# A change to a kernel

A Trainium2 kernel in Tile for eight cores. Each change is traced through the code before it is run; then its result is given, and at the end why.

## The inputs

From the reference program:

~~~python
D_MODEL = 1024
BATCH = 1
SEQ = 256
DEPTH = 1
CHUNK = 64
N_META = 16
ATT_HEADS = 8
HEAD_DIM = 64
ATT_WIDTH = ATT_HEADS * HEAD_DIM
Q_BLOCK = 128
SSM_WIDTH = D_MODEL // 2
SSM_GROUP = 16
SSM_GROUPS = SSM_WIDTH // SSM_GROUP
SSM_STATE = 64
N_EXPERTS = 32
TOP_K = 4
D_EXPERT = D_MODEL
SWIGLU_LIMIT = 7.0
SWIGLU_ALPHA = 1.702
LN_EPS = 1e-5
DEEPNORM_ALPHA = (2.0 * DEPTH) ** 0.25
DEEPNORM_BETA = (8.0 * DEPTH) ** -0.25
Q_OFF = 0
K_OFF = Q_OFF + ATT_WIDTH
V_OFF = K_OFF + ATT_WIDTH
F_OFF = V_OFF + ATT_WIDTH
U_OFF = F_OFF + ATT_HEADS
GA_OFF = U_OFF + SSM_WIDTH
GB_OFF = GA_OFF + D_MODEL
IN_COLS = GB_OFF + D_MODEL
kernel_name = "hybrid_fox_s5_moe_deepnorm"
~~~

## The kernel

This version passes the check below. Parts that the changes do not touch are left out, as marked.

~~~python
import math
import concourse.bass as bass
import concourse.tile as tile
from concourse import mybir
BF = mybir.dt.bfloat16
F32 = mybir.dt.float32
ALU = mybir.AluOpType
ACT = mybir.ActivationFunctionType
AX = mybir.AxisListType
G = [list(range(8))]
CORES = ("core_a", "core_b", "hbm")
EPS = 1e-5
ALPHA = 2.0 ** 0.25
LIM = 7.0
SWA = 1.702
NEG = -1.0e30
MAGIC = 12582912.0
TWO_PI = 6.283185
T = 272
NM = 16
NX = 256
CAP = 64
LIMIT = 212 * 1024 - 4256
Q_OFF, K_OFF, V_OFF, F_OFF, U_OFF, GA_OFF, GB_OFF = 0, 512, 1024, 1536, 1544, 2056, 3080
SYNC = mybir.DependencyInfo(mybir.DependencyClass.Sync, mybir.DependencyReason.DATA)
def input_shard_spec():
    s1 = {n: (None, CORES, None, None) for n in
          ("w_gate", "w_up", "w_down", "ssm_b_re", "ssm_b_im", "ssm_c_re", "ssm_c_im")}
    s2 = {n: (None, CORES, None) for n in
          ("b_gate", "b_up", "ssm_a_re", "ssm_a_im", "ssm_d", "w_o")}
    s3 = {n: (None, CORES) for n in ("b_f", "ssm_log_dt")}
    s4 = {n: (None, None, CORES) for n in ("w_up_a", "w_up_b")}
    return {**s1, **s2, **s3, **s4}
def kernel(tc, ins, outs):
    nc = tc.nc
    V, S, P, TE = nc.vector, nc.scalar, nc.gpsimd, nc.tensor
    out = outs[0]
    def bc(ap, shape):
        return ap.to_broadcast(shape)
    sbp = tc.alloc_tile_pool(name="sb", bufs=1)
    placed = []
    class Region:
        def __init__(self, t0, t1):
            self.t = (t0, t1)
        def tile(self, shape, dt, name, t=None, **_):
            t0, t1 = t or self.t
            n = 1
            for d in shape[1:]:
                n *= d
            size = -(-n * (2 if dt == BF else 4) // 32) * 32
            off = 0
            for o, z, a, b in sorted(placed):
                if a <= t1 and t0 <= b and o < off + size and off < o + z:
                    off = o + z
            placed.append((off, size, t0, t1))
            assert off + size <= LIMIT, (name, off, size)
            return sbp.tile(shape, dt, name=name, offset=off)
    cp = Region(0, 14)
    cq = Region(5, 14)
    mx = Region(0, 4)
    ep = Region(6, 14)
    wsub = {"w_gate0": (0, 7), "w_up0": (0, 7), "w_gate1": (0, 8), "w_up1": (0, 8), "w_gate2": (0, 9), "w_up2": (0, 9),
            "w_gate3": (0, 10), "w_up3": (5, 10), "w_down0": (5, 11), "w_down1": (5, 11), "w_down2": (8, 12),
            "w_down3": (8, 12)}
    wplace = {}
    for n, t in wsub.items():
        size = 16384
        off = 0
        for o, z, a, b in sorted(placed):
            if a <= t[1] and t[0] <= b and o < off + size and off < o + z:
                off = o + z
        placed.append((off, size, *t))
        wplace[n] = off
    def wtile(n):
        return sbp.tile([128, 8, 1024], BF, name=n, offset=wplace[n])
    pp = tc.alloc_tile_pool(name="ps", bufs=3, space=bass.MemoryType.PSUM)
    pp2 = tc.alloc_tile_pool(name="ps2", bufs=2, space=bass.MemoryType.PSUM)
    def ps(shape, dt=F32, name="ps"):
        return pp.tile(shape, dt, name=name, tag="ps")
    def ps2(shape, dt=F32, name="ps2"):
        return pp2.tile(shape, dt, name=name, tag="ps2")
# ... lines 82 to 85 left out
    ya_all = cp.tile([128, 4, NX], BF, name="ya_all", t=(0, 3))
    yb_all = cp.tile([128, 4, NX], BF, name="yb_all", t=(0, 3))
    rcv = cp.tile([128, 2, 1024], BF, name="rcv", t=(0, 5))
    xg = cp.tile([128, 2, 1024], BF, name="xg")
    cg = cp.tile([128, 2, 4], F32, name="cg")
    mixer_cc = tc.collective(replica_groups=G, sems=5,
                             shared_outs=[ya_all[:], yb_all[:], rcv[:], xg[:], cg[:]])
    cc = mixer_cc.__enter__()
    def send(k, dst, src, **pat):
        inc = cc.remote_dma_broadcast_einops(dst, src, remote_sem=cc.sems[k], **pat)
        cc.wait_inc(cc.sems[k], inc, acquire=[dst])
    hist = []
    DEPTH = 4
    wt = {}
    def chunk(n, c, h=None):
        nm, e = n[:-1], int(n[-1])
        if (nm, e) not in wt:
            wt[nm, e] = wtile(n)
        src = ins[nm][0, e].rearrange("(j p) f -> p j f", p=128)
        cs_, fs = (slice(c, c + 1), slice(0, 1024)) if h is None else (slice(c, c + 2), slice(512 * h, 512 * h + 512))
        d = nc.sync.dma_start(out=wt[nm, e][:, cs_, fs], in_=src[:, cs_, fs])
        if len(hist) >= DEPTH:
            tc.add_manual_dep(d.ins, hist[-DEPTH].ins.name, SYNC, reason="bound the loads in flight")
        hist.append(d)
    def stream(*names):
        for n in names:
            for c in range(8):
                chunk(n, c)
                yield
    st0 = stream("w_gate0", "w_up0", "w_gate1", "w_up1", "w_gate2", "w_up2", "w_gate3")
    xt = [mx.tile([128, 1024], BF, name=f"xt{i}", t=(0, 0)) for i in range(2)]
    mt = mx.tile([NM, 1024], BF, name="mt", t=(0, 0))
    lnv = mx.tile([16, 128], BF, name="lnv", t=(0, 0))
    vrow = cp.tile([80, 128], BF, name="vrow", t=(0, 0))
    bgl = mx.tile([128, 4], BF, name="bgl", t=(0, 2))
    win = mx.tile([128, 8, 513], BF, name="win", t=(0, 3))
    wi = ins["w_in"][0].rearrange("(j p) n -> p j n", p=128)
    def load_win(*parts):
        for (o, off, n) in parts:
            nc.sync.dma_start(out=win[:, :, o:o + n], in_=wi[:, :, bass.ds(pid * n + off, n)])
# ... lines 126 to 132 left out
    sd = mx.tile([64, 1], BF, name="sd", t=(0, 0))
    bf_t = mx.tile([65, 1], BF, name="bf_t")
    sb = mx.tile([128, 2, 2, 16], BF, name="sb", t=(0, 0))
    sc = mx.tile([64, 2, 64], BF, name="sc", t=(0, 0))
    next(st0)
    load_win((64, F_OFF, 1))
    nc.sync.dma_start(out=bf_t[64:65, :], in_=ins["b_f"][:, :])
    for ri, n in enumerate(("ssm_b_re", "ssm_b_im")):
        nc.sync.dma_start(out=sb[:, :, ri, :], in_=ins[n][0].rearrange("(i h) q c -> (h q) i c", i=2))
    load_win((65, Q_OFF, 64), (129, K_OFF, 64))
    load_win((193, V_OFF, 64))
    load_win((257, GA_OFF, 128))
    wo = mx.tile([128, 1024], BF, name="wo", t=(0, 4))
    xo = cp.tile([32, 1024], BF, name="xo", t=(0, 4))
    wr = cp.tile([128, 8, 32], BF, name="wr", t=(0, 5))
    br = cp.tile([1, 32], BF, name="br", t=(0, 5))
    wua = mx.tile([128, 4, 128], BF, name="wua", t=(0, 3))
    wub = mx.tile([128, 4, 128], BF, name="wub", t=(0, 3))
    wglu = mx.tile([128, 4, 512], BF, name="wglu", t=(0, 2))
    lnrow = {}
    onesb = cp.tile([128, 128], BF, name="onesb")
    lnone = cp.tile([97, 1024], BF, name="lnone", t=(0, 5))
    def rows(*names):
        for n, t in names:
            i = 32 * len(lnrow)
            row = lnone[i:i + 1]
            src = ins[n][0:1, :] if len(ins[n].shape) == 2 else ins[n].rearrange("(o d) -> o d", o=1)
            nc.sync.dma_start(out=row, in_=src)
            next(st0)
            lnrow[n] = (row, onesb[i:i + 1, :32], t)
    def spread(n):
        one, ones, t = lnrow[n]
        row = cp.tile([32, 1024], BF, name=n, t=t)
        for h in range(2):
            hs = slice(512 * h, 512 * h + 512)
            p_ = ps([32, 512], F32, name="ps_row")
            TE.matmul(p_[:], lhsT=ones, rhs=one[:, hs], start=True, stop=True)
            S.copy(row[:, hs], p_[:])
        lnrow[n] = row
    load_win((385, GB_OFF, 128))
# ... lines 173 to 175 left out
        for _ in range(3):
# ... lines 177 to 189 left out
    for _ in range(34):
        next(st0)
    idb = cp.tile([128, 128], BF, name="idb")
    mhalf = cp.tile([128, 1], F32, name="mhalf")
    dumt = mx.tile([1, 2], F32, name="dumt")
    hpi = mx.tile([128, 1], F32, name="hpi")
    hm = mx.tile([128, 8], F32, name="hm", t=(0, 0))
    cmask = mx.tile([128, 128], BF, name="cmask", t=(0, 2))
    tri = cp.tile([128, 128], BF, name="tri")
    onesf = cp.tile([128, 128], F32, name="onesf")
    eq4 = cp.tile([4, 128], BF, name="eq4")
    emf = cp.tile([128, 2, 32], F32, name="emf", t=(0, 2))
    ti = mx.tile([128, T], F32, name="ti", t=(0, 0))
    iot = cp.tile([128, CAP], F32, name="iot")
    spar = mx.tile([128, 2, 3], BF, name="spar", t=(0, 0))
    V.memset(idb[:], 0.0)
    V.memset(dumt[:], 0.0)
    V.memset(mhalf[:], -0.5)
# ... lines 208 to 216 left out
    V.memset(emf[:], 0.0)
    P.affine_select(out=idb[:], in_=idb[:], compare_op=ALU.not_equal, fill=1.0, base=0,
                    pattern=[[-1, 128]], channel_multiplier=1)
    P.dma_start(out=spar[:, :, 0], in_=ins["ssm_a_re"][0].rearrange("(i h) q -> (h q) i", i=2))
# ... lines 221 to 226 left out
    warm = mx.tile([128, 512], BF, name="warm", t=(0, 4))
    V.memset(warm[:], 0.0)
    def keep_warm(n, rhs=None):
        w_ = pp.tile([128, 512], F32, name="ps_w", tag="ps")
        for _ in range(n):
            TE.matmul(w_[:], lhsT=idb[:], rhs=warm[:] if rhs is None else rhs, start=True, stop=True)
    def preload(func):
        return S.activation(out=dumt[:, 1:2], in_=dumt[:, 0:1], func=func)
    preload(ACT.Exp)
    def rstd(ve, n, name, pool):
        rs = pool.tile([128, 1], F32, name=f"rs_{name}")
        P.tensor_tensor(out=rs[:n], in0=ve[:n], in1=mhalf[:n], op=ALU.pow)
        return rs
    def ln_stats(srcs, n, name, pool):
        st = pool.tile([128, 2, 6], F32, name=f"st_{name}")
        for i in range(2):
            V.bn_stats(out=st[:n, i, :], in_=srcs[i])
        mv = pool.tile([128, 2], F32, name=f"mv_{name}")
        V.bn_aggr(out=mv[:n, :], in_=st[:n])
        ve = pool.tile([128, 1], F32, name=f"ve_{name}")
        V.tensor_scalar(out=ve[:n], in0=mv[:n, 1:2], scalar1=EPS, scalar2=None, op0=ALU.add)
        return mv, rstd(ve, n, name, pool)
    def halves(t):
        return [t[:, 0:512], t[:, 512:1024]]
    def neg_mean_rs(mean, rs, n, name, pool):
        nm = pool.tile([128, 1], F32, name=f"nm_{name}")
        V.scalar_tensor_tensor(out=nm[:n], in0=mean, scalar=-1.0, in1=rs[:n], op0=ALU.mult, op1=ALU.mult)
        return nm
    xh = [mx.tile([128, 1024], BF, name=f"xh{i}", t=(0, 0)) for i in range(3)]
    mjunk = xh[2][:NM]
    msum = mx.tile([NM, 2], F32, name="msum")
    mneg = mx.tile([NM, 1], F32, name="mneg")
    mve = mx.tile([128, 1], F32, name="mve")
    mnm = mx.tile([NM, 1], F32, name="mnm")
    def ln_begin(srcs, name):
        st = mx.tile([128, 2, 6], F32, name=f"st_{name}")
        mv = mx.tile([128, 2], F32, name=f"mv_{name}")
        ve = mx.tile([128, 1], F32, name=f"ve_{name}")
        for i in range(2):
            V.bn_stats(out=st[:, i, :], in_=srcs[i])
        V.bn_aggr(out=mv[:], in_=st[:])
        V.tensor_scalar(out=ve[:], in0=mv[:, 1:2], scalar1=EPS, scalar2=None, op0=ALU.add)
        return mv, ve
    def normalise(i):
        mv, rs = lst[i]
        V.tensor_scalar(out=xh[i][:], in0=xt[i][:], scalar1=mv[:, 0:1], scalar2=rs[:], op0=ALU.subtract, op1=ALU.mult)
    keep_warm(13)
    S.activation(out=mjunk, in_=mt[:], func=ACT.Copy, accum_out=msum[:, 0:1])
    mv0, ve0 = ln_begin(halves(xt[0]), "in0")
    lst = [(mv0, rstd(ve0, 128, "in0", mx))]
    V.tensor_scalar(out=mneg[:], in0=msum[:, 0:1], scalar1=-1.0 / 1024, scalar2=None, op0=ALU.mult)
    S.activation(out=mjunk, in_=mt[:], func=ACT.Square, bias=mneg[:], accum_out=msum[:, 1:2])
    mv1_, ve1_ = ln_begin(halves(xt[1]), "in1")
    lst.append((mv1_, rstd(ve1_, 128, "in1", mx)))
    sp32 = mx.tile([128, 2, 3], F32, name="sp32")
    are, aim = sp32[:, :, 0], sp32[:, :, 1]
    dt_ = mx.tile([128, 2], F32, name="dt_")
    adt = mx.tile([128, 2], F32, name="adt")
    mag = mx.tile([128, 2], F32, name="mag")
    trn = mx.tile([128, 2], F32, name="trn")
    kk = mx.tile([128, 2], F32, name="kk")
    trna = mx.tile([128, 2], F32, name="trna")
    c1 = mx.tile([128, 2, 2], F32, name="c1")
    den = mx.tile([128, 2], F32, name="den")
    tA = mx.tile([128, 2, 2], F32, name="tA")
    V.tensor_copy(sp32[:], spar[:])
    S.activation(out=dt_[:], in_=sp32[:, :, 2], func=ACT.Exp)
    V.tensor_scalar(out=mve[:NM], in0=msum[:, 1:2], scalar1=1.0 / 1024, scalar2=EPS, op0=ALU.mult, op1=ALU.add)
    mrs = rstd(mve, NM, "meta", mx)
    V.tensor_tensor(out=adt[:], in0=are, in1=dt_[:], op=ALU.mult)
    S.activation(out=mag[:], in_=adt[:], func=ACT.Exp)
    normalise(0)
    V.scalar_tensor_tensor(out=trn[:], in0=aim, scalar=1.0 / (2 * math.pi), in1=dt_[:], op0=ALU.mult, op1=ALU.mult)
    V.tensor_scalar(out=kk[:], in0=trn[:], scalar1=MAGIC, scalar2=None, op0=ALU.add)
    normalise(1)
    V.tensor_scalar(out=xh[2][:NM], in0=mt[:], scalar1=mneg[:], scalar2=mrs[:NM], op0=ALU.add, op1=ALU.mult)
    V.tensor_scalar(out=kk[:], in0=kk[:], scalar1=-MAGIC, scalar2=None, op0=ALU.add)
    V.tensor_tensor(out=trn[:], in0=trn[:], in1=kk[:], op=ALU.subtract)
    preload(ACT.Sin)
    S.activation(out=trna[:], in_=trn[:], func=ACT.Abs)
    S.activation(out=c1[:, 0], in_=trna[:], func=ACT.Sin, scale=-TWO_PI, bias=hpi[:])
    S.activation(out=c1[:, 1], in_=trn[:], func=ACT.Sin, scale=TWO_PI)
    fr = slice(64, 65)
    nbf = mx.tile([65, 1], F32, name="nbf")
# ... lines 311 to 313 left out
    lnc = mx.tile([128, 16], F32, name="lnc")
    hT = [mx.tile([128, T], BF, name=f"hT{j}", t=(0, 3)) for j in range(8)]
# ... lines 316 to 325 left out
        V.tensor_scalar(out=hT[j][:], in0=tpx[0][:, j, :T], scalar1=lnc[:, j:j + 1], scalar2=lnc[:, 8 + j:9 + j],
                        op0=ALU.mult, op1=ALU.add)
        S.activation(out=hT[4 + j][:], in_=tpx[1][:, j, :T], func=ACT.Identity, scale=lnc[:, 4 + j:5 + j],
                     bias=lnc[:, 12 + j:13 + j])
    ph = mx.tile([128, 2, T], F32, name="ph", t=(0, 0))
    phr = mx.tile([128, 2, T], F32, name="phr", t=(0, 0))
    cs = mx.tile([128, 2, 2, T], F32, name="cs", t=(0, 2))
# ... lines 333 to 345 left out
    lb = mx.tile([128, 2, 2], F32, name="lb")
    tB = mx.tile([128, 2, 2], F32, name="tB")
    co = mx.tile([128, 2, 2], F32, name="co")
    bb = mx.tile([128, 2, 2, 16], F32, name="bb", t=(0, 0))
    m1 = mx.tile([128, 2, 2, 16], F32, name="m1", t=(0, 0))
    m2 = mx.tile([128, 2, 2, 16], F32, name="m2", t=(0, 0))
    bbl = mx.tile([128, 2, 2, 64], BF, name="bbl", t=(0, 0))
    V.tensor_tensor(out=tA[:, 0], in0=are, in1=are, op=ALU.mult)
    V.tensor_tensor(out=tA[:, 1], in0=aim, in1=aim, op=ALU.mult)
    V.tensor_tensor(out=den[:], in0=tA[:, 0], in1=tA[:, 1], op=ALU.add)
    V.reciprocal(den[:], den[:])
    V.tensor_tensor(out=lb[:], in0=c1[:], in1=bc(mag[:].unsqueeze(1), [128, 2, 2]), op=ALU.mult)
    V.tensor_scalar(out=lb[:, 0], in0=lb[:, 0], scalar1=-1.0, scalar2=None, op0=ALU.add)
    V.tensor_tensor(out=lb[:], in0=lb[:], in1=bc(den[:].unsqueeze(1), [128, 2, 2]), op=ALU.mult)
    V.tensor_tensor(out=tA[:], in0=lb[:], in1=bc(are.unsqueeze(1), [128, 2, 2]), op=ALU.mult)
    V.tensor_tensor(out=tB[:], in0=lb[:], in1=bc(aim.unsqueeze(1), [128, 2, 2]), op=ALU.mult)
    V.tensor_tensor(out=co[:, 0], in0=tA[:, 0], in1=tB[:, 1], op=ALU.add)
    V.tensor_tensor(out=co[:, 1], in0=tA[:, 1], in1=tB[:, 0], op=ALU.subtract)
    V.tensor_tensor(out=m1[:], in0=sb[:], in1=bc(co[:, 0].unsqueeze(2).unsqueeze(3), [128, 2, 2, 16]), op=ALU.mult)
    V.tensor_tensor(out=m2[:], in0=sb[:], in1=bc(co[:, 1].unsqueeze(2).unsqueeze(3), [128, 2, 2, 16]), op=ALU.mult)
    V.tensor_tensor(out=bb[:, :, 0], in0=m1[:, :, 0], in1=m2[:, :, 1], op=ALU.subtract)
    V.tensor_tensor(out=bb[:, :, 1], in0=m1[:, :, 1], in1=m2[:, :, 0], op=ALU.add)
    for i in range(2):
        V.tensor_tensor(out=bbl[:, i].rearrange("p r (g c) -> p r g c", g=4),
                        in0=bc(bb[:, i].unsqueeze(2), [128, 2, 4, 16]),
                        in1=bc(hm[:, 4 * i:4 * i + 4].unsqueeze(1).unsqueeze(3), [128, 2, 4, 16]), op=ALU.mult)
    gmask = mx.tile([64, 4], F32, name="gmask", t=(0, 0))
    V.tensor_reduce(out=gmask[:], in_=idb[:64, :64].rearrange("p (g c) -> p g c", g=4), axis=AX.X, op=ALU.add)
    def proj(c0, m, t0, t1, name):
        p_ = ps([128, 512], F32, name=name)
        for j in range(8):
            TE.matmul(p_[:m, :t1 - t0], lhsT=win[:, j, c0:c0 + m], rhs=hT[j][:, t0:t1], start=(j == 0), stop=(j == 7))
        return p_
    uT = mx.tile([64, T], BF, name="uT")
    f1 = mx.tile([65, T], F32, name="f1", t=(1, 2))
    ncum = mx.tile([65, T], F32, name="ncum", t=(1, 2))
    qT = mx.tile([64, NX], BF, name="qT")
    kT = mx.tile([64, T], BF, name="kT")
    vt = mx.tile([128, 3, 64], BF, name="vt")
    bbT = mx.tile([64, 2, 2, 128], BF, name="bbT")
    uf = proj(0, 65, 0, T, "ps_uf")
    S.copy(uT[:], uf[:64, :T])
    tp = pp.tile([64, 4, 128], BF, name="tp_bb", tag="r2p", bufs=1)
# ... lines 389 to 392 left out
    S.activation(out=phr[:], in_=ph[:], func=ACT.Abs)
    S.activation(out=cs[:, 1], in_=ph[:], func=ACT.Sin, scale=TWO_PI)
    S.activation(out=cs[:, 0], in_=phr[:], func=ACT.Sin, scale=-TWO_PI, bias=hpi[:])
    csb = mx.tile([128, 2, 2, T], BF, name="csb", t=(0, 2))
# ... lines 397 to 404 left out
    S.activation(out=f1[fr], in_=uf[fr, :T], func=ACT.Softplus, scale=-1.0, bias=nbf[fr])
    V.tensor_scalar(out=qT[:], in0=pq[:64, :NX], scalar1=0.125, scalar2=None, op0=ALU.mult)
    preload(ACT.Exp)
    S.copy(kT[:], pk[:64, :T])
    def log_f_sum():
        V.tensor_tensor_scan(out=ncum[fr], data0=bc(onesf[fr, 0:1], [1, T]), data1=f1[fr], initial=0.0, op0=ALU.mult,
                             op1=ALU.add)
    rab = "p (r a b) -> p r a b"
    arb = "p (a r b) -> p r a b"
    pr = [mx.tile([128, T], BF, name=f"pr{qi}", t=(2, 2)) for qi in range(2)]
    rsum = [mx.tile([128, 1], F32, name=f"rsum{qi}") for qi in range(2)]
    nmx = [mx.tile([128, 1], F32, name=f"nmx{qi}") for qi in range(2)]
    pT = mx.tile([128, 3, NX], BF, name="pT", t=(2, 2))
    def row_max(qi):
        ext = 144 + 128 * qi
        V.tensor_reduce(out=nmx[qi][:], in_=sco[qi][:, :ext], axis=AX.X, op=ALU.max, negate=True)
        S.activation(out=pr[qi][:, :ext], in_=sco[qi][:, :ext], func=ACT.Exp, bias=nmx[qi][:], accum_out=rsum[qi][:])
    def row_scale(qi):
        ext = 144 + 128 * qi
        V.reciprocal(rsum[qi][:], rsum[qi][:])
        V.tensor_scalar(out=pr[qi][:, :ext], in0=pr[qi][:, :ext], scalar1=rsum[qi][:], scalar2=None, op0=ALU.mult)
    t1 = [mx.tile([128, 2, T], F32, name=f"t1{i}", t=(2, 2)) for i in range(2)]
    t2 = [mx.tile([128, 2, T], F32, name=f"t2{i}", t=(2, 2)) for i in range(2)]
    z = [mx.tile([128, 2, T], BF, name=f"z{i}", t=(2, 2)) for i in range(2)]
    zz = [mx.tile([128, 2, 2, T], BF, name=f"zz{i}", t=(2, 2)) for i in range(2)]
    def rotate_in(i):
        V.tensor_tensor(out=t1[i][:], in0=bus[i][:, :, :T], in1=bc(cs[:, 0, i, :].unsqueeze(1), [128, 2, T]), op=ALU.mult)
        V.tensor_tensor(out=t2[i][:], in0=bus[i][:, :, :T], in1=bc(cs[:, 1, i, :].unsqueeze(1), [128, 2, T]), op=ALU.mult)
        P.tensor_tensor(out=t1[i][:, 1], in0=t1[i][:, 1], in1=t2[i][:, 0], op=ALU.subtract)
        V.tensor_tensor(out=t1[i][:, 0], in0=t1[i][:, 0], in1=t2[i][:, 1], op=ALU.add)
    def scan(i, ri):
        V.tensor_tensor_scan(out=z[i][:, ri], data0=bc(mag[:, i:i + 1], [128, T]), data1=t1[i][:, ri], initial=0.0,
                             op0=ALU.mult, op1=ALU.add)
    def rotate_out(i):
        for k in range(2):
            V.tensor_tensor(out=zz[i][:, k], in0=z[i][:], in1=bc(csb[:, k, i, :].unsqueeze(1), [128, 2, T]), op=ALU.mult)
# ... lines 441 to 451 left out
    pv = pp.tile([128, 3, 64], F32, name="ps_v", tag="r2p", bufs=1)
# ... lines 453 to 457 left out
    cbl = mx.tile([64, 2, 2, 2, 64], BF, name="cbl", t=(0, 0))
# ... lines 459 to 461 left out
    ddiag = mx.tile([64, 64], BF, name="ddiag")
    sd32 = mx.tile([64, 1], F32, name="sd32")
# ... lines 464 to 466 left out
    cT = mx.tile([128, 2, 3, 64], BF, name="cT")
# ... lines 468 to 483 left out
    def gate(c0, nm):
        p_ = proj(c0, 128, NM, T, "ps_" + nm)
        t_ = mx.tile([128, NX], F32, name="th_" + nm, t=(1, 4))
        S.activation(out=t_[:].rearrange(arb, r=8, a=2), in_=p_[:, :NX].rearrange(rab, r=8, a=2), func=ACT.Tanh, scale=0.5)
        th.append(t_)
# ... lines 489 to 491 left out
    pya = pp.tile([128, 512], F32, name="ps_ya", tag="r2p", bufs=1)
# ... lines 493 to 505 left out
    wgp = mx.tile([128, 4, 4, 128], BF, name="wgp", t=(1, 3))
# ... lines 507 to 509 left out
    yaT = mx.tile([64, NX], BF, name="yaT", t=(2, 3))
# ... lines 511 to 518 left out
    ybT = mx.tile([64, NX], BF, name="ybT", t=(2, 3))
    S.activation(out=ybT[:].rearrange(arb, r=8, a=2), in_=py[:64, :NX].rearrange(rab, r=8, a=2), func=ACT.Gelu_apprx_tanh)
    send(1, yb_all[:], ybT[:], repeat="R (a b) f -> S (R b) a f", sizes=dict(a=4))
    vcol = cp.tile([128, 80], F32, name="vcol")
# ... lines 523 to 527 left out
    bgh = mx.tile([128, 4], F32, name="bgh")
    V.tensor_scalar(out=bgh[:], in0=bgl[:], scalar1=0.5, scalar2=None, op0=ALU.mult)
    ah = cp.tile([32, 1024], F32, name="ah", t=(1, 4))
    mvo, rso = ln_stats(halves(xo), 32, "own", mx)
    em = cp.tile([128, 2, 32], BF, name="em")
# ... lines 533 to 536 left out
    tsel = cp.tile([128, 32], F32, name="tsel", t=(0, 4))
    V.tensor_reduce(out=tsel[:], in_=idb[:].rearrange("p (q t) -> p t q", q=4), axis=AX.X, op=ALU.add)
    blk = cp.tile([128, 128], F32, name="blk")
    epsr = cp.tile([1, 2], F32, name="epsr")
    V.memset(epsr[:, 0:1], 0.0)
    V.memset(epsr[:, 1:2], EPS)
    V.tensor_scalar(out=ah[:], in0=xo[:], scalar1=mvo[:32, 0:1], scalar2=rso[:32], op0=ALU.subtract, op1=ALU.mult)
    for h in range(2):
        hs = slice(512 * h, 512 * h + 512)
        P.tensor_tensor(out=ah[:, hs], in0=ah[:, hs], in1=lnrow["ln_in_g"][:, hs], op=ALU.mult)
        P.tensor_tensor(out=ah[:, hs], in0=ah[:, hs], in1=lnrow["ln_in_b"][:, hs], op=ALU.add)
    idf = cp.tile([32, 32], F32, name="idf")
    V.tensor_copy(idf[:], idb[:32, :32])
    idfa = cp.tile([32, 32], F32, name="idfa")
    V.tensor_scalar(out=idfa[:], in0=idf[:], scalar1=ALPHA, scalar2=None, op0=ALU.mult)
    wrg = cp.tile([128, 8, 32], F32, name="wrg", t=(1, 6))
    V.tensor_tensor(out=wrg[:], in0=wr[:], in1=bc(vcol[:, 0:8].unsqueeze(2), [128, 8, 32]), op=ALU.mult)
    ln1bb = cp.tile([128, 8], BF, name="ln1bb", t=(0, 5))
    V.tensor_copy(ln1bb[:], vcol[:, 8:16])
    pa = pp.tile([128, 512], F32, name="ps_a", tag="r2p", bufs=1)
    for k in range(4):
        TE.matmul(pa[:, :NX], lhsT=wua[:, k, :], rhs=ya_all[:, k, :], start=(k == 0), stop=(k == 3))
    ma = mx.tile([128, NX], F32, name="ma", t=(3, 4))
    mbt = mx.tile([128, NX], F32, name="mbt", t=(3, 4))
    mrg = mx.tile([128, NX], BF, name="mrg", t=(3, 4))
    V.scalar_tensor_tensor(out=ma[:], in0=th[0][:], scalar=1.0, in1=pa[:, :NX], op0=ALU.add, op1=ALU.mult)
    yb2 = mx.tile([128, 4, NX], BF, name="yb2", t=(3, 3))
    for m in range(4):
# ... lines 565 to 567 left out
        tg = mx.tile([128, NX], BF, name=f"tg{m}", t=(3, 3))
        S.activation(out=tg[:], in_=p_[:, :NX], func=ACT.Tanh, scale=0.5, bias=bgh[:, m:m + 1])
        V.scalar_tensor_tensor(out=yb2[:, m, :], in0=tg[:], scalar=1.0, in1=yb_all[:, m, :], op0=ALU.add, op1=ALU.mult)
    pb = ps([128, 512], F32, name="ps_b")
# ... lines 572 to 575 left out
    bdn = cp.tile([32, 1024], BF, name="bdn", t=(4, 8))
    nc.sync.dma_start(out=bdn[:], in_=ins["b_down"][0])
    next(st0)
    l2row = cp.tile([4, 2, 256], BF, name="l2row", t=(4, 8))
# ... lines 580 to 583 left out
    part = mx.tile([128, 2, 1024], BF, name="part", t=(4, 5))
    for a in range(2):
        for h in range(2):
            p_ = ps([128, 512], F32, name="ps_o")
            TE.matmul(p_[:], lhsT=mrg[:, 128 * a:128 * a + 128],
                      rhs=wo[:, 512 * h:512 * h + 512], start=True, stop=True)
            if h == 0:
                V.tensor_scalar(out=part[:, a, :512], in0=p_[:], scalar1=0.25, scalar2=None, op0=ALU.mult)
            else:
                S.activation(out=part[:, a, 512:], in_=p_[:], func=ACT.Copy, scale=0.25)
    P.affine_select(out=tri[:], in_=tri[:], compare_op=ALU.is_ge, fill=1.0, base=0,
                    pattern=[[-1, 128]], channel_multiplier=1)
# ... lines 596 to 602 left out
    for h in range(2):
        TE.matmul(r1p[h][:], lhsT=idfa[:], rhs=ah[:, 512 * h:512 * h + 512], start=True, stop=False)
    send(2, rcv[:], part[:], rearrange="R (S b) a f -> S (R b) a f", sizes=dict(b=16))
    pc_ = ps([32, 32], F32, name="ps_c")
    for j in range(8):
        TE.matmul(pc_[:], lhsT=bc(ln1bb[:, j:j + 1], [128, 32]), rhs=wr[:, j, :], start=(j == 0), stop=False)
    TE.matmul(pc_[:], lhsT=onesb[:1, :32], rhs=br[:], start=False, stop=True)
    crow = cp.tile([32, 32], F32, name="crow", t=(0, 6))
    V.tensor_copy(crow[:], pc_[:])
    for h in range(2):
        for a in range(2):
            TE.matmul(r1p[h][:], lhsT=em[:, a, :], rhs=rcv[:, a, 512 * h:512 * h + 512], start=False, stop=(a == 1))
    mv1, rs1 = ln_stats([r1p[0][:], r1p[1][:]], 32, "ln1", cq)
    nm1_ = neg_mean_rs(mv1[:32, 0:1], rs1, 32, "ln1", cq)
    xn = [cq.tile([32, 512], F32, name=f"xn{h}", t=(5, 8)) for h in range(2)]
    xnb = cq.tile([32, 1024], BF, name="xnb", t=(5, 6))
    V.tensor_scalar(out=xn[0][:], in0=r1p[0][:], scalar1=mv1[:32, 0:1], scalar2=rs1[:32], op0=ALU.subtract, op1=ALU.mult)
    S.activation(out=xn[1][:], in_=r1p[1][:], func=ACT.Identity, scale=rs1[:32], bias=nm1_[:32])
    V.tensor_copy(xnb[:, :512], xn[0][:])
    S.copy(xnb[:, 512:], xn[1][:])
    send(3, xg[:], xnb[:], repeat="R (a b) f -> S (R b) a f", sizes=dict(a=2))
    for _ in stream("w_up3", "w_down0", "w_down1"):
        pass
# ... lines 626 to 629 left out
    xnT = cq.tile([128, 8, 32], F32, name="xnT", t=(5, 6))
# ... lines 631 to 634 left out
    lg = cq.tile([32, 32], F32, name="lg")
    V.tensor_tensor(out=lg[:], in0=crow[:], in1=pl[:], op=ALU.add)
    t8 = cq.tile([32, 8], F32, name="t8")
    V.max(out=t8[:], in_=lg[:])
    nm1 = cq.tile([32, 1], F32, name="nm1")
    V.tensor_scalar(out=nm1[:], in0=t8[:, 0:1], scalar1=-1.0, scalar2=None, op0=ALU.mult)
    ex = cq.tile([32, 32], F32, name="ex")
    S.activation(out=ex[:], in_=lg[:], func=ACT.Exp, bias=nm1[:])
    exm = cq.tile([32, 32], F32, name="exm")
    sm = cq.tile([32, 1], F32, name="sm")
# ... lines 645 to 647 left out
    comb = cq.tile([32, 32], F32, name="comb")
    V.tensor_scalar(out=comb[:], in0=exm[:], scalar1=sm[:], scalar2=None, op0=ALU.mult)
    send(4, cg[:], comb[:], rearrange="R (a b) (S e) -> S (R b) a e", sizes=dict(a=2, e=4))
    combT = cq.tile([32, 32], BF, name="combT")
    ptc = ps([32, 32], F32, name="tp_cb")
    TE.transpose(ptc[:], comb[:], idf[:])
    S.copy(combT[:], ptc[:])
    spread("ln1_g")
    spread("ln1_b")
    keep_warm(2, wt["w_gate", 0][:, 0, :512])
    mixer_cc.__exit__(None, None, None)
    rcv2 = [ep.tile([128, 2, 512], BF, name=f"rcv2{h}", t=(6, 14)) for h in range(2)]
    og = ep.tile([128, 8, 256], BF, name="og", t=(6, 14))
    moe_cc = tc.collective(replica_groups=G, sems=4, shared_outs=[rcv2[0][:], rcv2[1][:], og[0:64], og[64:128]])
    cc = moe_cc.__enter__()
    msk = ep.tile([128, 2, 4], BF, name="msk")
    V.tensor_scalar(out=msk[:], in0=cg[:], scalar1=0.0, scalar2=None, op0=ALU.is_gt)
    prk = ps([128, 3, 4], F32, name="ps_rk")
    TE.matmul(prk[:, 0, :], lhsT=tri[:], rhs=msk[:, 0, :], start=True, stop=True)
    TE.matmul(prk[:, 1, :], lhsT=onesb[:], rhs=msk[:, 0, :], start=True, stop=False)
    TE.matmul(prk[:, 1, :], lhsT=tri[:], rhs=msk[:, 1, :], start=False, stop=True)
    for a in range(2):
        TE.matmul(prk[:, 2, :], lhsT=onesb[:], rhs=msk[:, a, :], start=(a == 0), stop=(a == 1))
    rk = ep.tile([128, 2, 4], F32, name="rk")
    V.scalar_tensor_tensor(out=rk[:], in0=prk[:, 0:2], scalar=1.0, in1=msk[:], op0=ALU.add, op1=ALU.mult)
    sel = ep.tile([128, 2, 4, CAP], BF, name="sel", t=(6, 6))
# ... lines 674 to 676 left out
    selc = ep.tile([128, 2, 4, CAP], BF, name="selc", t=(6, 8))
    for a in range(2):
        P.tensor_tensor(out=selc[:, a], in0=sel[:, a], in1=bc(cg[:, a, :].unsqueeze(2), [128, 4, CAP]), op=ALU.mult)
    most = ep.tile([1, 1], mybir.dt.int32, name="most")
    V.tensor_reduce(out=most[:], in_=prk[0:1, 2, :], axis=AX.X, op=ALU.max)
    xT = [ep.tile([128, 2, 4 * CAP], BF, name=f"xT{i}", t=(6, 10)) for i in range(4)]
    for i in range(4):
# ... lines 684 to 689 left out
        for b in range(2):
            j = 2 * i + b
            if i % 2 == 0:
                V.tensor_scalar(out=xT[i][:, b, :], in0=p_[:, b, :], scalar1=vcol[:, j:j + 1], scalar2=vcol[:, 8 + j:9 + j],
                                op0=ALU.mult, op1=ALU.add)
            else:
                S.activation(out=xT[i][:, b, :], in_=p_[:, b, :], func=ACT.Identity, scale=vcol[:, j:j + 1],
                             bias=vcol[:, 8 + j:9 + j])
    ct = ep.tile([128, 2, 2, 128], BF, name="ct", t=(6, 12))
    def slots():
        for a in range(2):
            tpc = ps([128, 2, 128], BF, name="tp_ct")
            for pr in range(2):
                TE.transpose(tpc[:, pr, :], selc[:, a, 2 * pr:2 * pr + 2, :].rearrange("p e s -> p (e s)"), idb[:])
            V.tensor_copy(ct[:, :, a, :], tpc[:])
    def residual():
        for h in range(2):
            hs = slice(512 * h, 512 * h + 512)
            P.tensor_tensor(out=xn[h][:], in0=xn[h][:], in1=lnrow["ln1_g"][:, hs], op=ALU.mult)
            P.tensor_tensor(out=xn[h][:], in0=xn[h][:], in1=lnrow["ln1_b"][:, hs], op=ALU.add)
        for q in range(4):
            qs = slice(32 * q, 32 * q + 32)
            fs = slice(256 * q, 256 * q + 256)
            TE.matmul(r2p[qs, :256], lhsT=idfa[:], rhs=xn[q // 2][:, 256 * (q % 2):256 * (q % 2) + 256], start=True, stop=False)
            TE.matmul(r2p[qs, :256], lhsT=combT[:], rhs=bdn[:, fs], start=False, stop=False)
        pl2 = ps([128, 512], F32, name="ps_l2")
        TE.matmul(pl2[:], lhsT=eq4[:], rhs=l2row[:].rearrange("q i f -> q (i f)"), start=True, stop=True)
        S.copy(l2[:].rearrange("p i f -> p (i f)"), pl2[:])
    def overflow():
        op = Region(12, 12)
        c2 = op.tile([128, 2, 4], F32, name="c2")
        V.tensor_scalar(out=c2[:], in0=rk[:], scalar1=float(CAP) + 0.5, scalar2=0.5, op0=ALU.is_ge, op1=ALU.mult)
        V.tensor_tensor(out=c2[:], in0=c2[:], in1=cg[:], op=ALU.mult)
        oy = op.tile([128, 512], BF, name="ov_y")
        xf = op.tile([128, 8, NX], BF, name="xf")
        for j in range(8):
            p_ = ps([128, 512], F32, name="ov_g")
            for a in range(2):
                TE.matmul(p_[:, 128 * a:128 * a + 128], lhsT=xg[:, a, 128 * j:128 * j + 128], rhs=idb[:],
                          start=True, stop=True)
            V.tensor_scalar(out=xf[:, j, :], in0=p_[:, :NX], scalar1=vcol[:, j:j + 1], scalar2=vcol[:, 8 + j:9 + j],
                            op0=ALU.mult, op1=ALU.add)
        ce = op.tile([128, 2, 1], F32, name="ov_c")
        og_, ou_, osg = (op.tile([128, NX], F32, name=f"ov_{n}") for n in ("gate", "up", "sig"))
        oac = op.tile([128, NX], BF, name="ov_ac")
        ow = op.tile([128, 2, 8, 128], BF, name="ov_w")
        od = op.tile([128, 1024], BF, name="ov_wd")
        ob_ = op.tile([128, 2], BF, name="ov_bias")
        obf = op.tile([128, 2], F32, name="ov_bias32")
        with tc.For_i(0, 4, 1) as e:
            V.tensor_copy(ce[:], c2[:, :, bass.ds(e, 1)])
            with tc.For_i(0, 8, 1) as j:
                for i, nm in enumerate(("gate", "up")):
                    nc.sync.dma_start(out=ow[:, i], in_=ins["w_" + nm][0, bass.ds(e, 1), :, bass.ds(j * 128, 128)]
                                      .rearrange("o (k p) f -> p (o k) f", p=128))
                    nc.sync.dma_start(out=ob_[:, i:i + 1], in_=ins["b_" + nm][0, bass.ds(e, 1), bass.ds(j * 128, 128)]
                                      .rearrange("o p -> p o"))
                nc.sync.dma_start(out=od[:], in_=ins["w_down"][0, bass.ds(e, 1), bass.ds(j * 128, 128), :]
                                  .rearrange("o p f -> p (o f)"))
                V.tensor_copy(obf[:], ob_[:])
                for i, o in enumerate((og_, ou_)):
                    p_ = ps([128, 512], F32, name="ov_gu")
                    for k in range(8):
                        TE.matmul(p_[:, :NX], lhsT=ow[:, i, k, :], rhs=xf[:, k, :], start=(k == 0), stop=(k == 7))
                    V.tensor_scalar(out=o[:], in0=p_[:, :NX], scalar1=obf[:, i:i + 1], scalar2=LIM,
                                    op0=ALU.add, op1=ALU.min)
                V.tensor_scalar(out=ou_[:], in0=ou_[:], scalar1=-LIM, scalar2=1.0, op0=ALU.max, op1=ALU.add)
                S.activation(out=osg[:], in_=og_[:], func=ACT.Tanh, scale=SWA * 0.5)
                V.tensor_tensor(out=ou_[:], in0=ou_[:], in1=og_[:], op=ALU.mult)
                V.scalar_tensor_tensor(out=oac[:], in0=osg[:], scalar=1.0, in1=ou_[:], op0=ALU.add, op1=ALU.mult)
                for a in range(2):
                    for h in range(2):
                        p_ = ps([128, 512], F32, name="ov_d")
                        TE.matmul(p_[:], lhsT=oac[:, 128 * a:128 * a + 128], rhs=od[:, 512 * h:512 * h + 512],
                                  start=True, stop=True)
                        V.tensor_scalar(out=oy[:], in0=p_[:], scalar1=ce[:, a, 0:1], scalar2=None, op0=ALU.mult)
                        TE.matmul(fpp[h][a][:], lhsT=idb[:], rhs=oy[:], start=False, stop=False)
    bgf = vcol[:, 16:80].rearrange("p (i e j) -> p i e j", i=2, e=4)
    r2p = pp.tile([128, 512], F32, name="r2p", tag="r2p", bufs=1)
    l2 = cq.tile([128, 2, 256], F32, name="l2", t=(7, 14))
    pp2.release()
    pp3 = tc.alloc_tile_pool(name="ps3", bufs=4, space=bass.MemoryType.PSUM)
    fpp = [[pp3.tile([128, 512], F32, name="ps_f", tag="ps_f") for _ in range(2)] for _ in range(2)]
    most_reg = nc.values_load(most[:], min_val=0, max_val=256)
    acts = []
    for e in range(4):
        gu = []
        for i, nm in enumerate(("w_gate", "w_up")):
            p_ = ps([128, 8, CAP], F32, name="ps_" + nm)
            for j in range(8):
                for k in range(8):
                    TE.matmul(p_[:, j, :], lhsT=wt[nm, e][:, k, 128 * j:128 * j + 128],
                              rhs=xT[k // 2][:, k % 2, CAP * e:CAP * e + CAP], start=(k == 0), stop=(k == 7))
            o = ep.tile([128, 8, CAP], F32, name=f"gu{i}_{e}", t=(7 + e, 7 + e))
            V.tensor_tensor(out=o[:], in0=p_[:], in1=bc(bgf[:, i, e].unsqueeze(2), [128, 8, CAP]), op=ALU.add)
            gu.append(o)
        gt, up = gu
        if e == 0:
            slots()
            for h in range(2):
                for c in range(0, 8, 2):
                    chunk("w_down2", c, h)
                    chunk("w_down3", c, h)
        V.tensor_scalar(out=gt[:], in0=gt[:], scalar1=LIM, scalar2=None, op0=ALU.min)
        sg = ep.tile([128, 8, CAP], F32, name=f"sg{e}", t=(7 + e, 7 + e))
        S.activation(out=sg[:], in_=gt[:], func=ACT.Tanh, scale=SWA * 0.5)
        V.tensor_scalar(out=up[:], in0=up[:], scalar1=LIM, scalar2=-LIM, op0=ALU.min, op1=ALU.max)
        V.scalar_tensor_tensor(out=up[:], in0=up[:], scalar=1.0, in1=gt[:], op0=ALU.add, op1=ALU.mult)
        ac = ep.tile([128, 8, CAP], BF, name=f"ac{e}", t=(7 + e, 12))
        V.scalar_tensor_tensor(out=ac[:], in0=sg[:], scalar=1.0, in1=up[:], op0=ALU.add, op1=ALU.mult)
        acts.append(ac)
        if e == 1:
            residual()
    fpb = [ep.tile([128, 2, 512], BF, name=f"fp{h}", t=(12, 14)) for h in range(2)]
    def down(pr, h, pd, js):
        for e_ in range(2):
            for j in js:
                for c in range(2):
                    TE.matmul(pd[c][64 * e_:64 * e_ + 64, :], lhsT=acts[2 * pr + e_][:, j, :],
                              rhs=wt["w_down", 2 * pr + e_][:, j, 512 * h + 256 * c:512 * h + 256 * c + 256],
                              start=(j == 0), stop=(j == 7))
    def down_out(pd, y_):
        V.tensor_scalar(out=y_[0][:], in0=pd[0][:], scalar1=0.5, scalar2=None, op0=ALU.mult)
        S.activation(out=y_[1][:], in_=pd[1][:], func=ACT.Copy, scale=0.5)
    def down_t(pr, h):
        yt = []
        for c in range(2):
            pt_ = ps([128, 2, 128], F32, name="ps_dt")
            for jb in range(2):
                f0 = 512 * h + 256 * c + 128 * jb
                for e_ in range(2):
                    for j in range(8):
                        TE.matmul(pt_[:, jb, 64 * e_:64 * e_ + 64], lhsT=wt["w_down", 2 * pr + e_][:, j, f0:f0 + 128],
                                  rhs=acts[2 * pr + e_][:, j, :], start=(j == 0), stop=(j == 7))
            t_ = ep.tile([128, 2, 128], BF, name=f"yt{pr}{h}{c}", t=(11 + pr, 12))
            if c == 1 and pr == 1:
                V.tensor_scalar(out=t_[:], in0=pt_[:], scalar1=0.5, scalar2=None, op0=ALU.mult)
            else:
                S.activation(out=t_[:], in_=pt_[:], func=ACT.Copy, scale=0.5)
            yt.append(t_)
        return yt
    def turn(yt, y_, between=()):
        for c in range(2):
            if c < len(between):
                down(1, 1, pd, between[c])
            tpy = ps([128, 256], BF, name="tp_y")
            for jb in range(2):
                TE.transpose(tpy[:, 128 * jb:128 * jb + 128], yt[c][:, jb, :], idb[:])
            if c == 0:
                S.copy(y_[c][:], tpy[:])
            else:
                V.tensor_copy(y_[c][:], tpy[:])
    ytiles = {(pr, h): [ep.tile([128, 256], BF, name=f"y{pr}{h}{c}", t=(11 + pr, 12)) for c in range(2)]
              for pr, h in ((1, 0), (1, 1))}
    y0 = [ep.tile([128, 512], BF, name=f"y0{h}", t=(11, 12)) for h in range(2)]
    def scatter(pr, h):
        for a in range(2):
            if pr == 0:
                TE.matmul(fpp[h][a][:], lhsT=ct[:, pr, a, :], rhs=y0[h][:], start=True, stop=False)
            else:
                for c in range(2):
                    TE.matmul(fpp[h][a][:, 256 * c:256 * c + 256], lhsT=ct[:, pr, a, :], rhs=ytiles[pr, h][c][:],
                              start=False, stop=(c == 1))
        if pr == 1:
            V.tensor_copy(fpb[h][:, 0, :], fpp[h][0][:])
            S.copy(fpb[h][:, 1, :], fpp[h][1][:])
            send(h, rcv2[h][:], fpb[h][:], rearrange="R (S b) a f -> S (R b) a f", sizes=dict(b=16))
    yts = [down_t(0, h) for h in range(2)]
    for h in range(2):
        tpy = ps([128, 512], BF, name="tp_y")
        for jb in range(4):
            TE.transpose(tpy[:, 128 * jb:128 * jb + 128], yts[h][jb // 2][:, jb % 2, :], idb[:])
        if h == 0:
            V.tensor_copy(y0[h][:], tpy[:])
        else:
            S.copy(y0[h][:], tpy[:])
    for h in range(2):
        scatter(0, h)
    with tc.If(most_reg > CAP):
        overflow()
    yt10 = down_t(1, 0)
    pd = [ps([128, 256], F32, name="ps_d") for _ in range(2)]
    turn(yt10, ytiles[1, 0], ((0, 1), (2, 3)))
    down(1, 1, pd, (4, 5))
    scatter(1, 0)
    down(1, 1, pd, (6, 7))
    down_out(pd, ytiles[1, 1])
    scatter(1, 1)
    for q in range(4):
        for a in range(2):
            TE.matmul(r2p[32 * q:32 * q + 32, :256], lhsT=em[:, a, :], rhs=rcv2[q // 2][:, a, 256 * (q % 2):256 * (q % 2) + 256],
                      start=False, stop=(a == 1))
    st2 = ep.tile([128, 6], F32, name="st2", t=(14, 14))
    V.bn_stats(out=st2[:], in_=r2p[:, :256])
    mq = ep.tile([128, 2], F32, name="mq")
    V.bn_aggr(out=mq[:], in_=st2[:])
    V.scalar_tensor_tensor(out=mq[:, 1:2], in0=mq[:, 0:1], scalar=mq[:, 0:1], in1=mq[:, 1:2], op0=ALU.mult, op1=ALU.add)
    pm = ps([128, 2], F32, name="ps_m")
    TE.matmul(pm[:], lhsT=onesf[0:1, :], rhs=epsr[:], start=True, stop=False)
    TE.matmul(pm[:], lhsT=blk[:], rhs=mq[:], start=False, stop=True)
    m2_ = ep.tile([128, 2], F32, name="m2_")
    V.tensor_copy(m2_[:], pm[:])
    nve = ep.tile([128, 1], F32, name="nve")
    V.scalar_tensor_tensor(out=nve[:], in0=m2_[:, 0:1], scalar=m2_[:, 0:1], in1=m2_[:, 1:2], op0=ALU.mult, op1=ALU.subtract)
    rs2 = ep.tile([128, 1], F32, name="rs2")
    V.tensor_scalar(out=nve[:], in0=nve[:], scalar1=-1.0, scalar2=None, op0=ALU.mult)
    P.tensor_tensor(out=rs2[:], in0=nve[:], in1=mhalf[:], op=ALU.pow)
    r2 = ep.tile([128, 256], F32, name="r2", t=(14, 14))
    V.scalar_tensor_tensor(out=r2[:], in0=r2p[:, :256], scalar=m2_[:, 0:1], in1=l2[:, 0, :], op0=ALU.subtract, op1=ALU.mult)
    ob = ep.tile([128, 256], BF, name="ob", t=(14, 14))
    V.scalar_tensor_tensor(out=ob[:], in0=r2[:], scalar=rs2[:], in1=l2[:, 1, :], op0=ALU.mult, op1=ALU.add)
    for h in range(2):
        send(2 + h, og[64 * h:64 * h + 64], ob[64 * h:64 * h + 64], repeat="R p f -> S p R f")
    moe_cc.__exit__(None, None, None)
    ov = out[0].rearrange("(r t) (q f) -> q t r f", r=8, q=4)
    for q in range(4):
        (nc.sync if q % 2 else nc.scalar).dma_start(out=ov[q], in_=og[32 * q:32 * q + 32])
    order.__exit__(None, None, None)
    pp3.release()
    pp.release()
    sbp.release()
~~~

## The check

Each version is built for the chip and then run in the instruction-level simulator with its race detector on. The run must end, and the outputs must be finite and agree with the reference within bounds. A version can fail by a data race, a semaphore race, a deadlock, NaN or inf, wrong values, a read of memory that it has not written, or a refusal by the build. The simulator fills memory that was never written with NaN and refuses most reads of bytes that still belong to an earlier tile. Tile gives a tile its slot at its first write; tiles of one tag take their slots in the order in which the code first writes them, while other ready work may be reordered; a deadlock over slots is found when the kernel is built.

## Change 1, to the kernel above

~~~diff
--- before.py
+++ after.py
@@ -102,7 +102,10 @@
         if (nm, e) not in wt:
             wt[nm, e] = wtile(n)
         src = ins[nm][0, e].rearrange("(j p) f -> p j f", p=128)
-        cs_, fs = (slice(c, c + 1), slice(0, 1024)) if h is None else (slice(c, c + 2), slice(512 * h, 512 * h + 512))
+        cs_, fs = slice(c, c + 1), slice(0, 1024)
+        if h is not None:
+            n_, w_ = (2, 512) if h == 0 else (4, 256)
+            cs_, fs = slice(c, c + n_), slice(h, h + w_)
         d = nc.sync.dma_start(out=wt[nm, e][:, cs_, fs], in_=src[:, cs_, fs])
         if len(hist) >= DEPTH:
             tc.add_manual_dep(d.ins, hist[-DEPTH].ins.name, SYNC, reason="bound the loads in flight")
@@ -656,9 +659,9 @@
     spread("ln1_b")
     keep_warm(2, wt["w_gate", 0][:, 0, :512])
     mixer_cc.__exit__(None, None, None)
-    rcv2 = [ep.tile([128, 2, 512], BF, name=f"rcv2{h}", t=(6, 14)) for h in range(2)]
+    rcv2 = [ep.tile([128, 2, n], BF, name=f"rcv2{h}", t=(6, 14)) for h, n in enumerate((512, 256, 256))]
     og = ep.tile([128, 8, 256], BF, name="og", t=(6, 14))
-    moe_cc = tc.collective(replica_groups=G, sems=4, shared_outs=[rcv2[0][:], rcv2[1][:], og[0:64], og[64:128]])
+    moe_cc = tc.collective(replica_groups=G, sems=5, shared_outs=[rcv2[0][:], rcv2[1][:], rcv2[2][:], og[0:64], og[64:128]])
     cc = moe_cc.__enter__()
     msk = ep.tile([128, 2, 4], BF, name="msk")
     V.tensor_scalar(out=msk[:], in0=cg[:], scalar1=0.0, scalar2=None, op0=ALU.is_gt)
@@ -763,13 +766,18 @@
                         TE.matmul(p_[:], lhsT=oac[:, 128 * a:128 * a + 128], rhs=od[:, 512 * h:512 * h + 512],
                                   start=True, stop=True)
                         V.tensor_scalar(out=oy[:], in0=p_[:], scalar1=ce[:, a, 0:1], scalar2=None, op0=ALU.mult)
-                        TE.matmul(fpp[h][a][:], lhsT=idb[:], rhs=oy[:], start=False, stop=False)
+                        if h == 0:
+                            TE.matmul(fpq[a][:], lhsT=idb[:], rhs=oy[:], start=False, stop=False)
+                        else:
+                            for c in range(2):
+                                TE.matmul(fpq[2 + c][:, 256 * a:256 * a + 256], lhsT=idb[:],
+                                          rhs=oy[:, 256 * c:256 * c + 256], start=False, stop=False)
     bgf = vcol[:, 16:80].rearrange("p (i e j) -> p i e j", i=2, e=4)
     r2p = pp.tile([128, 512], F32, name="r2p", tag="r2p", bufs=1)
     l2 = cq.tile([128, 2, 256], F32, name="l2", t=(7, 14))
     pp2.release()
     pp3 = tc.alloc_tile_pool(name="ps3", bufs=4, space=bass.MemoryType.PSUM)
-    fpp = [[pp3.tile([128, 512], F32, name="ps_f", tag="ps_f") for _ in range(2)] for _ in range(2)]
+    fpq = [pp3.tile([128, 512], F32, name="ps_f", tag="ps_f") for _ in range(4)]
     most_reg = nc.values_load(most[:], min_val=0, max_val=256)
     acts = []
     for e in range(4):
@@ -786,8 +794,8 @@
         gt, up = gu
         if e == 0:
             slots()
-            for h in range(2):
-                for c in range(0, 8, 2):
+            for h in (0, 512, 768):
+                for c in range(0, 8, 4 if h else 2):
                     chunk("w_down2", c, h)
                     chunk("w_down3", c, h)
         V.tensor_scalar(out=gt[:], in0=gt[:], scalar1=LIM, scalar2=None, op0=ALU.min)
@@ -800,17 +808,14 @@
         acts.append(ac)
         if e == 1:
             residual()
-    fpb = [ep.tile([128, 2, 512], BF, name=f"fp{h}", t=(12, 14)) for h in range(2)]
-    def down(pr, h, pd, js):
+    fpb = ep.tile([128, 2, 512], BF, name="fp0", t=(12, 14))
+    fpc = [ep.tile([128, 2, 256], BF, name=f"fp1{c}", t=(12, 14)) for c in range(2)]
+    def down(c, js):
+        f0 = 512 + 256 * c
         for e_ in range(2):
             for j in js:
-                for c in range(2):
-                    TE.matmul(pd[c][64 * e_:64 * e_ + 64, :], lhsT=acts[2 * pr + e_][:, j, :],
-                              rhs=wt["w_down", 2 * pr + e_][:, j, 512 * h + 256 * c:512 * h + 256 * c + 256],
-                              start=(j == 0), stop=(j == 7))
-    def down_out(pd, y_):
-        V.tensor_scalar(out=y_[0][:], in0=pd[0][:], scalar1=0.5, scalar2=None, op0=ALU.mult)
-        S.activation(out=y_[1][:], in_=pd[1][:], func=ACT.Copy, scale=0.5)
+                TE.matmul(pd[c][64 * e_:64 * e_ + 64, :], lhsT=acts[2 + e_][:, j, :],
+                          rhs=wt["w_down", 2 + e_][:, j, f0:f0 + 256], start=(j == 0), stop=(j == 7))
     def down_t(pr, h):
         yt = []
         for c in range(2):
@@ -828,32 +833,8 @@
                 S.activation(out=t_[:], in_=pt_[:], func=ACT.Copy, scale=0.5)
             yt.append(t_)
         return yt
-    def turn(yt, y_, between=()):
-        for c in range(2):
-            if c < len(between):
-                down(1, 1, pd, between[c])
-            tpy = ps([128, 256], BF, name="tp_y")
-            for jb in range(2):
-                TE.transpose(tpy[:, 128 * jb:128 * jb + 128], yt[c][:, jb, :], idb[:])
-            if c == 0:
-                S.copy(y_[c][:], tpy[:])
-            else:
-                V.tensor_copy(y_[c][:], tpy[:])
-    ytiles = {(pr, h): [ep.tile([128, 256], BF, name=f"y{pr}{h}{c}", t=(11 + pr, 12)) for c in range(2)]
-              for pr, h in ((1, 0), (1, 1))}
     y0 = [ep.tile([128, 512], BF, name=f"y0{h}", t=(11, 12)) for h in range(2)]
-    def scatter(pr, h):
-        for a in range(2):
-            if pr == 0:
-                TE.matmul(fpp[h][a][:], lhsT=ct[:, pr, a, :], rhs=y0[h][:], start=True, stop=False)
-            else:
-                for c in range(2):
-                    TE.matmul(fpp[h][a][:, 256 * c:256 * c + 256], lhsT=ct[:, pr, a, :], rhs=ytiles[pr, h][c][:],
-                              start=False, stop=(c == 1))
-        if pr == 1:
-            V.tensor_copy(fpb[h][:, 0, :], fpp[h][0][:])
-            S.copy(fpb[h][:, 1, :], fpp[h][1][:])
-            send(h, rcv2[h][:], fpb[h][:], rearrange="R (S b) a f -> S (R b) a f", sizes=dict(b=16))
+    y1 = [ep.tile([128, 256], BF, name=f"y1{c}", t=(12, 12)) for c in range(4)]
     yts = [down_t(0, h) for h in range(2)]
     for h in range(2):
         tpy = ps([128, 512], BF, name="tp_y")
@@ -863,21 +844,51 @@
             V.tensor_copy(y0[h][:], tpy[:])
         else:
             S.copy(y0[h][:], tpy[:])
-    for h in range(2):
-        scatter(0, h)
+    for a in range(2):
+        TE.matmul(fpq[a][:], lhsT=ct[:, 0, a, :], rhs=y0[0][:], start=True, stop=False)
+    for c in range(2):
+        for a in range(2):
+            TE.matmul(fpq[2 + c][:, 256 * a:256 * a + 256], lhsT=ct[:, 0, a, :], rhs=y0[1][:, 256 * c:256 * c + 256],
+                      start=(a == 0), stop=False)
     with tc.If(most_reg > CAP):
         overflow()
     yt10 = down_t(1, 0)
-    pd = [ps([128, 256], F32, name="ps_d") for _ in range(2)]
-    turn(yt10, ytiles[1, 0], ((0, 1), (2, 3)))
-    down(1, 1, pd, (4, 5))
-    scatter(1, 0)
-    down(1, 1, pd, (6, 7))
-    down_out(pd, ytiles[1, 1])
-    scatter(1, 1)
+    pd = [ps([128, 256], F32, name="ps_d")]
+    for c in range(2):
+        tpy = ps([128, 256], BF, name="tp_y")
+        for jb in range(2):
+            TE.transpose(tpy[:, 128 * jb:128 * jb + 128], yt10[c][:, jb, :], idb[:])
+        if c == 0:
+            S.copy(y1[c][:], tpy[:])
+        else:
+            V.tensor_copy(y1[c][:], tpy[:])
+    down(0, range(4))
+    for a in range(2):
+        for c in range(2):
+            TE.matmul(fpq[a][:, 256 * c:256 * c + 256], lhsT=ct[:, 1, a, :], rhs=y1[c][:], start=False, stop=(c == 1))
+    V.tensor_copy(fpb[:, 0, :], fpq[0][:])
+    S.copy(fpb[:, 1, :], fpq[1][:])
+    send(0, rcv2[0][:], fpb[:], rearrange="R (S b) a f -> S (R b) a f", sizes=dict(b=16))
+    down(0, range(4, 8))
+    pd.append(ps([128, 256], F32, name="ps_d"))
+    V.tensor_scalar(out=y1[2][:], in0=pd[0][:], scalar1=0.5, scalar2=None, op0=ALU.mult)
+    down(1, range(4))
+    for c in range(2):
+        if c == 1:
+            down(1, range(4, 8))
+            S.activation(out=y1[3][:], in_=pd[1][:], func=ACT.Copy, scale=0.5)
+        for a in range(2):
+            TE.matmul(fpq[2 + c][:, 256 * a:256 * a + 256], lhsT=ct[:, 1, a, :], rhs=y1[2 + c][:],
+                      start=False, stop=(a == 1))
+        fv = fpq[2 + c][:].rearrange("p (a f) -> p a f", a=2)
+        if c == 0:
+            V.tensor_copy(fpc[c][:], fv)
+        else:
+            S.copy(fpc[c][:], fv)
+        send(1 + c, rcv2[1 + c][:], fpc[c][:], rearrange="R (S b) a f -> S (R b) a f", sizes=dict(b=16))
     for q in range(4):
         for a in range(2):
-            TE.matmul(r2p[32 * q:32 * q + 32, :256], lhsT=em[:, a, :], rhs=rcv2[q // 2][:, a, 256 * (q % 2):256 * (q % 2) + 256],
+            TE.matmul(r2p[32 * q:32 * q + 32, :256], lhsT=em[:, a, :], rhs=rcv2[max(q - 1, 0)][:, a, 256 * (q == 1):256 * (q == 1) + 256],
                       start=False, stop=(a == 1))
     st2 = ep.tile([128, 6], F32, name="st2", t=(14, 14))
     V.bn_stats(out=st2[:], in_=r2p[:, :256])
@@ -887,19 +898,17 @@
     pm = ps([128, 2], F32, name="ps_m")
     TE.matmul(pm[:], lhsT=onesf[0:1, :], rhs=epsr[:], start=True, stop=False)
     TE.matmul(pm[:], lhsT=blk[:], rhs=mq[:], start=False, stop=True)
-    m2_ = ep.tile([128, 2], F32, name="m2_")
-    V.tensor_copy(m2_[:], pm[:])
     nve = ep.tile([128, 1], F32, name="nve")
-    V.scalar_tensor_tensor(out=nve[:], in0=m2_[:, 0:1], scalar=m2_[:, 0:1], in1=m2_[:, 1:2], op0=ALU.mult, op1=ALU.subtract)
+    V.scalar_tensor_tensor(out=nve[:], in0=pm[:, 0:1], scalar=pm[:, 0:1], in1=pm[:, 1:2], op0=ALU.mult, op1=ALU.subtract)
     rs2 = ep.tile([128, 1], F32, name="rs2")
     V.tensor_scalar(out=nve[:], in0=nve[:], scalar1=-1.0, scalar2=None, op0=ALU.mult)
     P.tensor_tensor(out=rs2[:], in0=nve[:], in1=mhalf[:], op=ALU.pow)
     r2 = ep.tile([128, 256], F32, name="r2", t=(14, 14))
-    V.scalar_tensor_tensor(out=r2[:], in0=r2p[:, :256], scalar=m2_[:, 0:1], in1=l2[:, 0, :], op0=ALU.subtract, op1=ALU.mult)
+    V.scalar_tensor_tensor(out=r2[:], in0=r2p[:, :256], scalar=pm[:, 0:1], in1=l2[:, 0, :], op0=ALU.subtract, op1=ALU.mult)
     ob = ep.tile([128, 256], BF, name="ob", t=(14, 14))
     V.scalar_tensor_tensor(out=ob[:], in0=r2[:], scalar=rs2[:], in1=l2[:, 1, :], op0=ALU.mult, op1=ALU.add)
     for h in range(2):
-        send(2 + h, og[64 * h:64 * h + 64], ob[64 * h:64 * h + 64], repeat="R p f -> S p R f")
+        send(3 + h, og[64 * h:64 * h + 64], ob[64 * h:64 * h + 64], repeat="R p f -> S p R f")
     moe_cc.__exit__(None, None, None)
     ov = out[0].rearrange("(r t) (q f) -> q t r f", r=8, q=4)
     for q in range(4):
~~~

### Trace

1. The hunks in diff order.
- `chunk`: `h` becomes a column offset; 2 rows by 512 columns at 0, else 4 rows by 256.
- `rcv2`: three tiles of 512, 256 and 256 columns; `sems=5`; five shared outputs.
- `overflow` and `fpp`: four banks `fpq`, tag `ps_f`. `fpq[0..1]` hold the two token halves of columns 0..511. `fpq[2+c]` holds both halves of columns 512+256c onward.
- The `w_down2`/`w_down3` loads: offsets 0, 512 and 768.
- `fpb`, `fpc`, `down`, `y1`: renamed and resized SBUF tiles; `down` works on one `pd[c]`.
- The tail: `turn`, `scatter` and `down_out` written inline; sends 0, 1 and 2.
- The `r2p` matmuls: new index into `rcv2`.
- The `m2_` copy is removed, so three reads move to PSUM tile `pm`; the last sends use semaphores 3 and 4.

2. Loads. At `h=0`, c = 0, 2, 4, 6 gives rows c..c+1 and columns 0..511. At `h=512` and `h=768`, c = 0 and 4 gives rows 0..3 and 4..7, columns 512..767 and 768..1023. Every byte of `[8, 1024]` is covered once for both weights. The DMA count is 8+4+4 = 16, as before. `down_t(1, 0)` reads columns 0..511 and `down` reads `f0 = 512 + 256 * c`; both lie in loaded pieces.

3. Receive tiles and semaphores. The bytes per partition are 2048+1024+1024, the old 2×2048. Sends use k = 0, then `1 + c` = 1 and 2, then `3 + h` = 3 and 4. Five indices, each used once, fit `sems=5`, and each destination is a listed shared output.

4. Does the half-bank start in `fpq[2 + c]` lose data? For c=0, a=0 uses `start=True` on columns 0..255: the bank's bits clear in all four quadrants and 0..255 become set. For a=1, `start=False` meets clear bits on 256..511 and overwrites. The Trainium skill's PSUM page describes this idiom, first flag only on the first matmul in the bank with disjoint columns. Both matmuls are on TensorE, whose matmuls complete in program order by that skill. Columns never written are not added to, so the NaN fill is not read. The second pass, a=0 and a=1 with `start=False`, adds onto set bits. Closed.

5. Overflow. For h=0 it adds into `fpq[a][:]`, 512 columns. For h=1 it splits `oy` at 256c and adds into `fpq[2 + c][:, 256 * a:...]`. Bits are set everywhere by then, and the layout matches step 4. `fpq` is bound before `overflow()` is called.

6. Slots of tag `ps`, three of them. After the If, first writes come as `ps_dt` 0, `ps_dt` 1, `tp_y` 0, `tp_y` 1, `pd[0]`, `pd[1]`, `pm`. `tp_y` 1 needs `ps_dt` 0 released, which its ScalarE copy does. `pd[0]` takes the slot of `ps_dt` 1, read by VectorE. `pd[1]` takes that of `tp_y` 0, read by `S.copy`. `pm` needs `tp_y` 1 read. No wait points at a later write, so no cycle appears. Banks: 3 `ps`, 1 `r2p`, 4 `ps_f`, eight in all.

7. `down`. `down(0, range(4))` starts j=0 for e_=0 on partitions 0..63 and for e_=1 on 64..127, which are different quadrants, so neither start clears the other. `down(0, range(4, 8))` continues with `start=False`, stopping at j=7. The same holds for `pd[1]`, appended before its first use. `y1[2]` and `y1[3]` are written from completed `pd` tiles before their `fpq` matmuls. `y1[0..1]` come from `tpy`.

8. Evacuation. `fv` views `fpq[2 + c]` as `[128, 2, 256]`, matching `fpc[c]`. While VectorE reads `fpq[2]`, TensorE writes `pd[1]`, then `fpq[3]`, other banks. The `r2p` index: q=0 is tile 0 at column 0, q=1 tile 0 at 256, q=2 tile 1 at 0, q=3 tile 2 at 0. Those are columns 0, 256, 512 and 768. Correct.

9. The `m2_` removal. Who supplies the operands now? `pm = ps([128, 2], F32, name="ps_m")` is PSUM, written by the two matmuls before the read, so the bytes exist. The `r2` line has `in0=r2p` in PSUM, `scalar=pm[:, 0:1]` as a pointer and `in1=l2[:, 0, :]` in SBUF: one PSUM tensor, legal. The new `nve` line is `in0=pm[:, 0:1], scalar=pm[:, 0:1], in1=pm[:, 1:2]`. Are there two PSUM tensor inputs? The scalar is a pointer and does not count, but `in0` and `in1` are both tensors, both in PSUM. The Trainium skill's PSUM page allows a VectorE instruction at most one tensor input from PSUM, and says the chip reads the second as zeros without raising an error.

10. The consequence if it runs: `nve` becomes mean² − 0, the next line negates it to −mean², and `pow` with −0.5 of a negative number gives NaN, which reaches `rs2` and `ob`. Before the change, `m2_` in SBUF supplied all three operands, so the removed copy kept the rule.

11. Weighing. Loads, semaphores, slots, written bits and indices close. One fault remains and is certain on every schedule: an illegal operand pair in the `nve` instruction. It breaks an operand rule visible from memory spaces alone, so a refusal when the kernel is built would meet it first. If the instruction is let through with the chip's behaviour, NaN in the output is the next forecast. Refusal by the build is the likelier first failure.

Verdict before the run: the build refuses it (chance of passing: 10 in 100).

### Result

The version was refused by the build.

~~~text
ValueError: I-2025: both tensor inputs of this Vector instruction are in PSUM, and the engine takes the second as zeros. Copy one of them to SBUF first
I-2025 was traced at kernel.py:1003
~~~

## Trying a fix

Step 9 found this fault. I-2025 at kernel.py:1003 is the `nve` instruction, whose tensor inputs `pm[:, 0:1]` and `pm[:, 1:2]` both lie in PSUM. Passing `pm[:, 1:2]` as a second pointer scalar of `tensor_scalar` leaves one tensor input and needs no copy.

~~~diff
--- before.py
+++ after.py
@@ -900,5 +900,5 @@
     TE.matmul(pm[:], lhsT=blk[:], rhs=mq[:], start=False, stop=True)
     nve = ep.tile([128, 1], F32, name="nve")
-    V.scalar_tensor_tensor(out=nve[:], in0=pm[:, 0:1], scalar=pm[:, 0:1], in1=pm[:, 1:2], op0=ALU.mult, op1=ALU.subtract)
+    V.tensor_scalar(out=nve[:], in0=pm[:, 0:1], scalar1=pm[:, 0:1], scalar2=pm[:, 1:2], op0=ALU.mult, op1=ALU.subtract)
     rs2 = ep.tile([128, 1], F32, name="rs2")
     V.tensor_scalar(out=nve[:], in0=nve[:], scalar1=-1.0, scalar2=None, op0=ALU.mult)
~~~

The patched line computes mean times mean minus `pm[:, 1:2]`, the same value as before, with one PSUM tensor input and two F32 pointer scalars. The `r2` line keeps `r2p` as its only PSUM tensor. No tile, slot or byte is added. The new risk is a refusal of two pointer scalars in PSUM, or a fault elsewhere in the rewritten tail that the refusal hid. Both look unlikely. Chance of passing: 86 in 100.

The patched version passed the check.

The run confirms that the check accepts the `nve` line with two pointer scalars in PSUM, and that the refusal hid no later fault that this check finds; the patched version was not run on a chip. The patch cures the fault and gives up nothing: the `m2_` copy stays removed and no ordering is added. The other hunks passed together, and none was tested alone.

## Why change 1 failed

The Trainium skill's PSUM page gives the rule: a VectorE instruction may take at most one tensor input from PSUM, and pointer scalars do not count.

Before the change, `V.tensor_copy(m2_[:], pm[:])` put both columns into an SBUF tile. The `nve` line then read only SBUF, and the `r2` line had one PSUM tensor, `r2p`, which it still has.

On a chip. The build refuses this version, so no program exists and nothing reaches a chip.

The trace in hindsight. The forecast was right. Step 9 decided it: it placed `in0` and `in1` of the `nve` line in PSUM, and left the pointer scalar out of the count.

Step 1 is false in "three reads move to PSUM tile `pm`": four operands move, three in the `nve` instruction and one in the `r2` line.

Step 10's NaN path was not run; that `pow` of a negative gives NaN there was a guess, and the refusal comes first.

The patched version differs from the failing one only in the `nve` line, so its pass supports the closings on loads, semaphores, slots and the half-bank starts in that check.

To carry over. When a change points a VectorE operand at a PSUM tile, as deleting a PSUM-to-SBUF copy does, list that instruction's tensor inputs and count those in PSUM, leaving out pointer scalars: at most one may be there.
